# A change to a kernel

A Trainium2 kernel in Tile. Each change is traced through the code before it is run; then its result is given, and at the end why.

## The inputs

From the reference program:

~~~python
D_MODEL = 1024
BATCH = 1
SEQ = 256
DEPTH = 2
CHUNK = 64
N_MIXERS = 2
D_FF = 2816
S5_WIDTH = D_MODEL
S5_GROUP_CH = 16
S5_GROUPS = S5_WIDTH // S5_GROUP_CH
S5_STATE = 64
DT_MIN = 0.001
DT_MAX = 0.1
GMLP_BLOCK = 128
GMLP_WIDTH = D_MODEL
GMLP_HEADS = 8
GMLP_HEAD_CH = GMLP_WIDTH // GMLP_HEADS
DN_ALPHA = (2.0 * DEPTH) ** 0.25
DN_BETA = (8.0 * DEPTH) ** -0.25
LN_EPS = 1e-5
N_S5_LAYERS = (DEPTH + 1) // 2
N_GMLP_LAYERS = DEPTH // 2
kernel_name = "hybrid_s5_gmlp_macaron_deepnorm"
~~~

The reference program's inputs, by name, type and shape:

~~~text
x: float32 [1, 256, 1024]
ln_g: float32 [2, 3, 1024]
ln_b: float32 [2, 3, 1024]
ffn_w_in: float32 [2, 2, 1024, 5632]
ffn_w_out: float32 [2, 2, 2816, 1024]
s5_w_in: float32 [1, 1024, 1024]
s5_a_re: float32 [1, 64, 64]
s5_a_im: float32 [1, 64, 64]
s5_log_dt: float32 [1, 64]
s5_b_re: float32 [1, 64, 64, 16]
s5_b_im: float32 [1, 64, 64, 16]
s5_c_re: float32 [1, 64, 16, 64]
s5_c_im: float32 [1, 64, 16, 64]
s5_d: float32 [1, 1024]
s5_w_glu: float32 [1, 1024, 1024]
s5_b_glu: float32 [1, 1024]
s5_w_out: float32 [1, 1024, 1024]
g_w_in: float32 [1, 1024, 2048]
g_b_in: float32 [1, 2048]
g_ln_g: float32 [1, 1024]
g_ln_b: float32 [1, 1024]
g_w_s: float32 [1, 8, 128, 128]
g_b_s: float32 [1, 8, 128]
g_w_out: float32 [1, 1024, 1024]
~~~

## The kernel

This version passes the check below. Parts that the changes do not touch are left out, as marked.

~~~python
import math
from contextlib import ExitStack
import concourse.bass as bass
import concourse.tile as tile
from concourse import mybir
from concourse.masks import make_identity
from concourse._compat import with_exitstack
F32 = mybir.dt.float32
F32R = mybir.dt.float32r
I32 = mybir.dt.int32
AF = mybir.ActivationFunctionType
ALU = mybir.AluOpType
PSUM = bass.MemoryType.PSUM
P = 128
D = 1024
KD = D // P
SEQ = 256
DFF = 2816
FC = 256
NCH = DFF // FC
ALPHA = math.sqrt(2.0)
EPS = 1e-5
HEADS = 8
PAIRS = 32
CT = 8
T = 4
NS = SEQ // T
TWO_PI = (6.28125, 0.0019350051879882812, 3.019916050561733e-07)
LN2 = (0.693359375, -2.12194440e-4)
ROUND = 1.5 * 2.0 ** 23
SUB = 2048
SUBS = (("ffn", 0, 0), ("s5", 0, 1), ("ffn", 0, 2), ("ffn", 1, 0), ("gmlp", 1, 1), ("ffn", 1, 2))
N_SPLIT = 5
N_RAW = 3
N_Q = 6
PREP_US = 1.4
class Stream:
    def __init__(self, nc, raw_pool, split_pool):
        self.nc, self.raw_pool, self.split_pool = nc, raw_pool, split_pool
        self.specs, self.raws, self.parts = [], {}, {}
        self.n_loaded = self.n_split = self.n_done = 0
        self.background = []
        self.limit = None
        self.early = lambda: None
        self.lazy = False
        self.unfinished = []
    def add(self, *parts):
        self.specs.append(parts)
        return len(self.specs) - 1
    def load(self):
        i = self.n_loaded
        raw = self.raw_pool.tile([P, SUB], F32, tag="raw", name=f"raw{i}")
        for dst, src in self.specs[i]:
            self.nc.sync.dma_start(out=dst(raw), in_=src)
        self.raws[i] = raw
        self.n_loaded += 1
    def next_block(self):
        i = self.n_split
        if i == self.n_loaded:
            self.load()
        raw = self.raws.pop(i)
        hi = self.split_pool.tile([P, SUB], F32R, tag="hi", name=f"hi{i}")
        lo = self.split_pool.tile([P, SUB], F32R, tag="lo", name=f"lo{i}")
        self.parts[i] = (hi, lo)
        self.n_split += 1
        return raw, hi, lo
    def finish(self):
        todo, self.unfinished = self.unfinished, []
        for f in todo:
            f()
    def split(self, pieces=1, eng=None):
        nc = self.nc
        if self.lazy:
# ... lines 74 to 84 left out
    def split_pieces(self, n):
        nc = self.nc
        raw, hi, lo = self.next_block()
        def piece(p):
            s = slice(p * SUB // n, (p + 1) * SUB // n)
            nc.scalar.copy(hi[:, s], raw[:, s])
            nc.vector.tensor_tensor(lo[:, s], raw[:, s], hi[:, s].bitcast(F32), op=ALU.subtract)
        return piece
    def split_slowly(self):
        nc = self.nc
        raw, hi, lo = self.next_block()
        nc.scalar.copy(hi, raw)
        def rest(p):
            s = slice(p, p + SUB // 2)
            nc.vector.tensor_tensor(lo[:, s], raw[:, s], hi[:, s].bitcast(F32), op=ALU.subtract)
            if p and self.n_loaded < len(self.specs):
                self.load()
        return [lambda p=p: rest(p) for p in (0, SUB // 2)]
    def fill(self):
        end = len(self.specs) if self.limit is None else self.limit
        while self.n_loaded < end and self.n_loaded - self.n_split + len(self.unfinished) < N_RAW:
            self.load()
    def tick(self, n=1, pieces=1, eng=None):
        self.finish()
        self.fill()
        while n and self.n_split < len(self.specs) and self.n_split - self.n_done < N_SPLIT:
            self.split(pieces, eng)
            self.fill()
            n -= 1
        if self.background:
            self.background.pop(0)()
    def get(self, i):
        while self.n_split <= i:
            assert self.n_split - self.n_done < N_SPLIT
            self.tick()
        if self.n_split - i <= len(self.unfinished):
            self.finish()
        return self.parts[i]
    def done(self, i):
        self.parts.pop(i)
        self.n_done += 1
@with_exitstack
def hybrid(ctx: ExitStack, tc: tile.TileContext, a: dict, out: bass.AP, subs=SUBS):
    nc = tc.nc
    pool = lambda name, bufs, **kw: ctx.enter_context(tc.tile_pool(name=name, bufs=bufs, **kw))
# ... lines 130 to 133 left out
    g_p = pool("g", 2)
# ... lines 135 to 139 left out
    ident = const.tile([P, P], F32, name="ident")
    make_identity(nc, ident)
    zero = const.tile([P, P], F32R, name="zero")
    nc.gpsimd.memset(zero.bitcast(F32), 0.0)
    mhalf = const.tile([P, 1], F32, name="mhalf")
    nc.gpsimd.memset(mhalf, -0.5)
    h = [const.tile([P, D], F32, name=f"h{t}") for t in range(2)]
    xt = xt_p.tile([P, 2, 2, KD, P], F32R, name="xt")
    xth, xtl = ([xt[:, t, j] for t in range(2)] for j in range(2))
    ws = Stream(nc, raw_p, split_p)
    def transpose_split(src, hi, lo, n, perm=False):
        ps = mm_p.tile([P, 512], F32, tag="mm", name="tps")
        for j in range(n):
            nc.tensor.transpose(ps[:, j * P:(j + 1) * P], src[:, j * P:(j + 1) * P], ident)
        v = ps[:, :n * P].rearrange("p (n t) -> p n t", n=n)
        if perm:
            v = v.rearrange("p n (k t) -> p n t k", t=T)
            hi, lo = (x.rearrange("p n (t k) -> p n t k", t=T) for x in (hi, lo))
        nc.scalar.copy(hi, v)
        nc.vector.tensor_tensor(lo, v, hi.bitcast(F32), op=ALU.subtract)
    def make_xt(t, perm=False, parts=range(2)):
        for g in parts:
            s = slice(4 * g, 4 * g + 4)
            transpose_split(h[t][:, 512 * g:512 * g + 512], xth[t][:, s], xtl[t][:, s], 4, perm)
    def mm3(ps, xh, xl, wh, wl, start, stop):
        nc.tensor.matmul(ps, xh, wh, start=start, stop=False)
        nc.tensor.matmul(ps, xh, wl, start=False, stop=False)
        nc.tensor.matmul(ps, xl, wh, start=False, stop=stop)
    def mm3t(ps, wh, wl, k, start, stop):
        xh, xl = (xt[:, :, j, k] for j in range(2))
        nc.tensor.matmul(ps, wh, xh, start=start, stop=False)
        nc.tensor.matmul(ps, wh, xl, start=False, stop=False)
        nc.tensor.matmul(ps, wl, xh, start=False, stop=stop)
    def load_ln(li, si, eng):
        g = ln_p.tile([P, D], F32, tag="gam", name="gam")
        b = ln_p.tile([P, D], F32, tag="bet", name="bet")
        eng.dma_start(out=g, in_=a["ln_g"][li, si:si + 1, :].broadcast_to([P, D]))
        eng.dma_start(out=b, in_=a["ln_b"][li, si:si + 1, :].broadcast_to([P, D]))
        return g, b
    def rstd_of(mv, eps):
        rstd = st_p.tile([P, 2], F32, tag="rstd", name="rstd")
        nc.gpsimd.tensor_scalar(rstd[:, 0:1], mv[:, 1:2], eps, 1.0, op0=ALU.add, op1=ALU.mult)
        nc.gpsimd.tensor_tensor(rstd[:, 1:2], rstd[:, 0:1], mhalf, op=ALU.pow)
        return rstd[:, 1:2]
    def normalize(dst, src, mv, rstd, g, b):
        for n in range(2):
            s = slice(512 * n, 512 * n + 512)
            nc.vector.scalar_tensor_tensor(src[:, s], in0=src[:, s], scalar=mv[:, 0:1], in1=g[:, s], op0=ALU.subtract, op1=ALU.mult)
        for n in range(2):
            s = slice(512 * n, 512 * n + 512)
            nc.vector.scalar_tensor_tensor(dst[:, s], in0=src[:, s], scalar=rstd, in1=b[:, s], op0=ALU.mult, op1=ALU.add)
    def layernorm_half(t, acc, n, hscale, sums=None):
        if sums is None:
            sums = (ln_p.tile([P, D], F32, tag="r", name="r", bufs=2), st_p.tile([P, 2, 6], F32, tag="bst", name="bst"))
        r, st = sums
        s = slice(512 * n, 512 * n + 512)
        nc.vector.scalar_tensor_tensor(r[:, s], in0=h[t][:, s], scalar=hscale, in1=acc, op0=ALU.mult, op1=ALU.add)
        nc.vector.bn_stats(st[:, n], r[:, s])
        return sums
    def layernorm(t, acc, gb, hscale, eps, sums):
        r, st = layernorm_half(t, acc[1], 1, hscale, sums)
        mv = st_p.tile([P, 2], F32, tag="mv", name="mv")
        nc.vector.bn_aggr(mv, st)
        normalize(h[t], r, mv, rstd_of(mv, eps), *gb)
    def add_cols(w, col, width):
        ids = []
        for kh in range(2):
            src = w[512 * kh:512 * kh + 512, col:col + width].rearrange("(k p) n -> p k n", p=P)
            ids.append(ws.add((lambda raw: raw.rearrange("p (k n) -> p k n", k=4), src)))
        return ids
    def add_rows(w, row):
        src = w[row:row + 256, :].rearrange("(k p) n -> p k n", p=P)
        return ws.add((lambda raw: raw.rearrange("p (k n) -> p k n", k=2), src))
    def in_mm(ids, t, ps, ks):
        for k in ks:
            wh, wl = ws.get(ids[k // 4])
            s = slice(512 * (k % 4), 512 * (k % 4) + 512)
            mm3(ps, xth[t][:, k], xtl[t][:, k], wh[:, s], wl[:, s], k == 0, k == KD - 1)
    def done(ids):
        for i in ids:
            ws.done(i)
    def new_acc():
        return [acc_p.tile([P, 512], F32, tag="acc", name="acc") for _ in range(2)]
# ... lines 223 to 273 left out
    def ffn(ids, li, si, first, last):
# ... lines 275 to 277 left out
        def new_gt(c, m):
            if (c, m) not in gts:
                gts[c, m] = gt_p.tile([P, 2, SEQ], F32R, tag="gt", name="gt")
            return gts[c, m]
        def finish_g():
            while pend:
                c, t, g = pend.pop(0)
                ps = mm_p.tile([P, 2, P], F32, tag="mm", name="tps")
                for m in range(2):
                    nc.tensor.transpose(ps[:, m], g[:, m * P:(m + 1) * P], ident)
                for m in range(2):
                    hi, lo = (new_gt(c, m)[:, j, P * t:P * t + P] for j in range(2))
                    nc.scalar.copy(hi, ps[:, m])
                    nc.vector.tensor_tensor(lo, ps[:, m], hi.bitcast(F32), op=ALU.subtract)
        def in_act(c, t, ps):
            sgg = g_p.tile([P, 2, FC], F32, tag="sgg", name="sgg")
            sg, g = sgg[:, 0], sgg[:, 1]
            nc.scalar.activation(sg, ps[:, :FC], AF.Silu)
            nc.vector.tensor_tensor(g, ps[:, FC:], sg, op=ALU.mult)
            pend.append((c, t, g))
        def step_in(c, t):
            ps = mm_p.tile([P, 512], F32, tag="mm", name="ips")
            in_mm(ids["in"][c], t, ps, range(4))
            if t:
                finish_g()
            ws.tick()
            in_mm(ids["in"][c], t, ps, range(4, KD))
            in_act(c, t, ps)
            if t == 1:
                done(ids["in"][c])
            ws.tick()
        def chunk_in(c):
            for m in range(2):
                ps = mm_p.tile([P, 2, SEQ], F32, tag="mm", name="ips")
# ... lines 312 to 326 left out
        def act_t(c, m, ps):
            sgg = g_p.tile([P, 2, SEQ], F32, tag="sgg", name="sgg")
            sg, g = sgg[:, 0], sgg[:, 1]
            x = new_gt(c, m)
            nc.scalar.activation(sg, ps[:, 0], AF.Silu)
            nc.vector.tensor_tensor(g, ps[:, 1], sg, op=ALU.mult)
            later.append((x, g))
        later = []
        def split_gt():
            while later:
                x, g = later.pop()
                nc.scalar.copy(x[:, 0], g)
                nc.vector.tensor_tensor(x[:, 1], g, x[:, 0].bitcast(F32), op=ALU.subtract)
        def start_in():
            ps = [mm_p.tile([P, 512], F32, tag="mm", name="ips") for _ in range(2)]
# ... lines 342 to 369 left out
        def mm_out(c, t, n, kt, ps):
            gh, gl = (gts[c, kt][:, j, P * t:P * t + P] for j in range(2))
            wh, wl = ws.get(ids["out"][c])
            s = slice(D * kt + 512 * n, D * kt + 512 * n + 512)
            mm3(ps, gh, gl, wh[:, s], wl[:, s], c == 0 and kt == 0, c == NCH - 1 and kt == 1)
        def step_out(c, t):
            if c == 0:
                acc[t] = new_acc()
            for kt in range(2):
                for n in range(2):
                    mm_out(c, t, n, kt, acc[t][n])
            if t == 1:
                ws.done(ids["out"][c])
            split_gt()
            ws.tick()
# ... lines 385 to 394 left out
        ws.lazy = True
# ... lines 396 to 402 left out
        ws.lazy = False
# ... lines 404 to 409 left out
        def mm(j, t, n, kt, ps):
            wh, wl = ws.get(ids[j])
            k = 2 * j + kt
            s = slice(D * kt + 512 * n, D * kt + 512 * n + 512)
            mm3(ps, *operand(k, t), wh[:, s], wl[:, s], k == 0, k == KD - 1)
# ... lines 415 to 421 left out
    def plan_gmlp():
        cols = [add_cols(a["g_w_in"][0], c, 512) for c in (1024, 1536, 0, 512)]
        return cols, [add_rows(a["g_w_out"][0], 256 * b) for b in range(4)]
    def load_gmlp(pool):
        row = lambda ap: ap.broadcast_to([P, ap.shape[-1]])
        b_v = pool.tile([P, D], F32, name="b_v")
        nc.gpsimd.dma_start(out=b_v, in_=row(a["g_b_in"][0:1, D:2 * D]))
        vg = pool.tile([P, D], F32, name="vg")
        nc.gpsimd.dma_start(out=vg, in_=row(a["g_ln_g"][0:1, :]))
        vb = pool.tile([P, D], F32, name="vb")
        nc.gpsimd.dma_start(out=vb, in_=row(a["g_ln_b"][0:1, :]))
        b_u = load_column(pool, a["g_b_in"][0, 0:D], "b_u")
        b_s = pool.tile([P, HEADS, P], F32, name="b_s")
        nc.gpsimd.dma_start(out=b_s.rearrange("p h i -> p (h i)"), in_=row(a["g_b_s"].rearrange("o h i -> o (h i)")))
        w_s = pool.tile([P, HEADS, P], F32, name="w_s")
        nc.gpsimd.dma_start(out=w_s, in_=a["g_w_s"][0].rearrange("h i j -> i h j"))
        w_st = pool.tile([P, HEADS, P], F32, name="w_st")
        return b_v, vg, vb, b_u, b_s, w_s, w_st
    def prepare_gmlp(par):
        w_s, w_st = par[5:]
        for q in range(2):
            ps = mm_p.tile([P, 512], F32, tag="mm", name="wps")
            for j in range(4):
                nc.tensor.transpose(ps[:, j * P:(j + 1) * P], w_s[:, 4 * q + j], ident)
            nc.scalar.copy(w_st[:, 4 * q:4 * q + 4], ps.rearrange("p (h i) -> p h i", h=4))
        nc.gpsimd.memset(w_st[64:128, :, 0:64], 0.0)
    def gmlp(plan, par, pool, li, si, first, last):
        cols, rows = plan
        b_v, vg, vb, b_u, b_s, _, w_st = par
        v = [pool.tile([P, D], F32, name=f"v{t}") for t in range(2)]
        u = [pool.tile([P, SEQ], F32, name=f"u{h}") for h in range(HEADS)]
        def step_v(c, t):
            ps = mm_p.tile([P, 512], F32, tag="mm", name="zps")
            in_mm(cols[c], t, ps, range(4))
            ws.tick()
            in_mm(cols[c], t, ps, range(4, KD))
            if t == 1:
                done(cols[c])
            ws.tick()
            return c, t, ps
        def act_v(c, t, ps):
            z = v[t][:, 512 * c:512 * c + 512]
            nc.vector.tensor_tensor(z, ps, b_v[:, 512 * c:512 * c + 512], op=ALU.add)
            nc.scalar.activation(z, z, AF.Gelu_apprx_tanh)
        def step_u(hd):
            ids = cols[2 + hd // 4]
            ps = mm_p.tile([P, SEQ], F32, tag="mm", name="zps")
            for k in range(KD):
                wh, wl = ws.get(ids[k // 4])
                s = slice(512 * (k % 4) + P * (hd % 4), 512 * (k % 4) + P * (hd % 4) + P)
                mm3t(ps, wh[:, s], wl[:, s], k, k == 0, k == KD - 1)
            nc.scalar.activation(u[hd], ps, AF.Gelu_apprx_tanh, bias=b_u[:, hd:hd + 1])
            if hd % 4 == 3:
                done(ids)
            ws.tick()
        def norm_v(t):
            st = st_p.tile([P, 2, 6], F32, tag="bst", name="bst")
            for n in range(2):
                nc.vector.bn_stats(st[:, n], v[t][:, 512 * n:512 * n + 512])
            mv = st_p.tile([P, 2], F32, tag="mv", name="mv")
            nc.vector.bn_aggr(mv, st)
            normalize(v[t], v[t], mv, rstd_of(mv, EPS), vg, vb)
        def spatial(hd):
            ps = mm_p.tile([P, 2, 2, P], F32, tag="mm", name="sps")
            for j in range(2):
                for t in range(2):
                    nc.tensor.matmul(ps[:, j, t], v[t][:, (hd + j) * P:(hd + j + 1) * P], w_st[:, hd + j], start=True, stop=True)
            for j in range(2):
                us = u[hd + j].rearrange("p (t i) -> p t i", t=2)
                x = g_p.tile([P, 2, P], F32, tag="sgg", name="x")
                nc.vector.tensor_tensor(x, ps[:, j], b_s[:, hd + j].unsqueeze(1).broadcast_to([P, 2, P]), op=ALU.add)
                nc.vector.tensor_tensor(us, us, x, op=ALU.mult)
        gated = []
        def split_g(hd):
            x = (gt_p if hd < 7 else g_p).tile([P, 2, SEQ], F32R, tag="gt" if hd < 7 else "sgg", name="gated")
            nc.scalar.copy(x[:, 0], u[hd])
            nc.vector.tensor_tensor(x[:, 1], u[hd], x[:, 0].bitcast(F32), op=ALU.subtract)
            gated.append(x)
# ... lines 500 to 515 left out
    def load_column(pool, src, name):
        t = pool.tile([P, CT], F32, name=name)
        with nc.allow_non_contiguous_dma(reason="1024 values, transposed"):
            nc.sync.dma_start(out=t, in_=src.rearrange("(j p) -> p j", p=P))
        return t
    def plan_s5():
        cols = [add_cols(a["s5_w_in"][0], c, 512) for c in (0, 512)]
        glu = [add_rows(a["s5_w_glu"][0], 256 * b) for b in range(4)]
        return cols, glu, [add_rows(a["s5_w_out"][0], 256 * b) for b in range(4)]
    def prepare_s5(sm, qp, dram):
        V, G, A = nc.vector, nc.gpsimd, nc.scalar
        MUL, ADD, SUB, MAX, MIN = ALU.mult, ALU.add, ALU.subtract, ALU.max, ALU.min
        small = lambda name: sm.tile([P, PAIRS], F32, tag="sm", name=name, bufs=8)
        both = lambda name: sm.tile([P, 2, PAIRS], F32, tag="pr", name=name, bufs=2)
        big = lambda name, shape: qp.tile(shape, F32, tag="q", name=name)
        over = lambda x, n: x.unsqueeze(len(x.shape)).broadcast_to([*x.shape, n])
        twice = lambda x: x.unsqueeze(1).broadcast_to([x.shape[0], 2, *x.shape[1:]])
        def tt(o, x, y, op, e=V):
            e.tensor_tensor(o, x, y, op=op)
            return o
        def ts(o, x, s1, op0, s2=None, op1=None, e=V):
            if op1 is None:
                s2, op1 = 1.0, MUL
            e.tensor_scalar(o, x, s1, s2, op0=op0, op1=op1)
            return o
        def stt(o, x, s, op0, y, op1):
            V.scalar_tensor_tensor(o, in0=x, scalar=s, in1=y, op0=op0, op1=op1)
            return o
        m4 = sm.tile([P, PAIRS], F32, name="m4")
        val = {}
        res = {"m4": m4, "sm": sm, "rows": dram.tile([CT, P, 2, 4, P], F32, name="rows"), "tc": dram.tile([CT, P, D], F32, name="tc"),
               "k": dram.tile([P, CT * 3 * 32], F32, name="kd"), "cf": dram.tile([P, T, 2 * PAIRS], F32, name="cf")}
        def cmul(o, x, y):
            p, q = both("p"), both("q")
            tt(p, x, twice(y[:, 0]), MUL)
            tt(q, x, twice(y[:, 1]), MUL)
            tt(o[:, 0], p[:, 0], q[:, 1], SUB)
            tt(o[:, 1], p[:, 1], q[:, 0], ADD)
        def loads():
            x = val["raw"] = big("s5a", [PAIRS, 4, P])
            for j, nm in enumerate(("s5_a_re", "s5_a_im")):
                G.dma_start(out=x[:, j], in_=a[nm][0].rearrange("(q g) p -> q (g p)", g=2))
            val["dt2"] = sm.tile([PAIRS, 2], F32, name="dt2")
            G.dma_start(out=val["dt2"], in_=a["s5_log_dt"][0].rearrange("(q g) -> q g", g=2))
            for j, nm in enumerate(("s5_d", "s5_b_glu")):
                G.dma_start(out=x[CT * j:CT * j + CT, 3], in_=a[nm][0].rearrange("(j p) -> j p", p=P))
        def turn_a():
            x = val["raw"]
            A.copy(x[:, 2].rearrange("q (g p) -> q g p", g=2), over(val["dt2"], 64))
            ps = mm_p.tile([P, 512], F32, tag="mm", name="aps")
# ... lines 566 to 575 left out
            dg = sm.tile([P, 2 * CT], F32, name="dg")
# ... lines 577 to 596 left out
        def angle():
            tt(val["ad"], val["aa"], twice(val["dt"]), MUL)
            th, n = val["ad"][:, 1], small("n")
            ts(n, th, 1.0 / (2.0 * math.pi), MUL, ROUND, ADD)
            ts(n, n, -ROUND, ADD)
            for part in TWO_PI:
                stt(th, n, -part, MUL, th, ADD)
            ts(th, th, 3.1415925, MIN, -3.1415925, MAX)
            z = val["zs"][0]
            A.activation(z[:, 0], th, AF.Sin, scale=0.5)
            A.activation(z[:, 1], th, AF.Sin)
# ... lines 608 to 638 left out
        def spread():
            G.dma_start(out=res["cf"], in_=val["cfs"].rearrange("p t r j -> p t (r j)"))
            for t in range(T):
                G.dma_start(out=val["cqs"][32 * t:32 * t + 32].rearrange("p s r j -> p s (r j)"),
                            in_=res["cf"][:, t].rearrange("(s p) x -> p s x", p=32))
            A.copy(val["bf"], val["cf"][T - 1])
        def seed(i):
            z, o = val["zs"][i], val["zs"][i + 1]
            sq, s = (sm.tile([P, *n, PAIRS], F32, tag=f"z{len(n)}", name="zq", bufs=1) for n in ((2,), ()))
            tt(sq, z, z, MUL, G)
            tt(o[:, 0], sq[:, 0], sq[:, 1], SUB, G)
            tt(o[:, 1], z[:, 0], z[:, 1], MUL, G)
            ts(o[:, 1], o[:, 1], 2.0, MUL, e=G)
            tt(sq, o, o, MUL, G)
            tt(s, sq[:, 0], sq[:, 1], ADD, G)
            ts(s, s, -0.5, MUL, 1.5, ADD, e=G)
            tt(o, o, twice(s), MUL, G)
        def base_table(level):
            if level == 0:
                val["base"] = ln_p.tile([P, 2, PAIRS, 16], F32, tag="gam", name="base")
# ... lines 659 to 664 left out
            t = sm.tile([P, 256], F32, tag="fm", name="bt", bufs=2)[:, 0:PAIRS * L].rearrange("p (q k) -> p q k", k=L)
            tt(oc, c, zc, MUL, G)
            tt(t, s, zn, MUL, G)
            tt(oc, oc, t, SUB, G)
            tt(os, c, zn, MUL, G)
            tt(t, s, zc, MUL, G)
            tt(os, os, t, ADD, G)
        def table(r, level):
            q = slice(8 * r, 8 * r + 8)
            if level == 4:
                val["tb"] = big("tb", [P, 2, 8, NS])
                A.copy(val["tb"][:, :, :, 0:16], val["base"][:, :, q])
            L, z, tb = 1 << level, val["zs"][level + 2], val["tb"]
            x = ln_p.tile([P, 2, 2, 8, 32], F32, tag="r", name="tx", bufs=2)[:, :, :, :, 0:L]
            for j in range(2):
                tt(x[:, j], tb[:, :, :, 0:L], twice(over(z[:, j, q], L)), MUL)
            tt(tb[:, 0, :, L:2 * L], x[:, 0, 0], x[:, 1, 1], SUB)
            tt(tb[:, 1, :, L:2 * L], x[:, 0, 1], x[:, 1, 0], ADD)
            if level == 5:
                for i in range(2):
                    nc.sync.dma_start(out=res["tc"][2 * r + i, :, 0:512].rearrange("p (j x) -> p j x", j=2),
                                in_=tb[:, :, 4 * i:4 * i + 4].rearrange("p j q k -> p j (q k)"))
        def load_b(part):
            bq = val["bq", part] = big("bq", [P, 2, 8, 4, 16])
            for j, nm in enumerate(("s5_b_re", "s5_b_im")):
                src = a[nm][0].rearrange("(q g) (b p) c -> g b p q c", g=2, b=2)
                for sq in range(4):
                    nc.sync.dma_start(out=bq[0:32, j, :, sq], in_=src[sq // 2, sq % 2][:, 8 * part:8 * part + 8])
        def copy_b(part, n):
            bq = val["bq", part]
            A.copy(bq[n:2 * n], bq[0:n])
        def clear_rows():
            val["s"] = ln_p.tile([P, 8, 4, 2, 16], F32, tag="bet", name="s")
            G.memset(val["s"], 0.0)
        def b_rows(j, part):
            h = slice(8 * part, 8 * part + 8)
            prod = ln_p.tile([P, 2, 8, 4, 16], F32, tag="r", name="prod", bufs=2)
            for i in range(2):
                tt(prod[:, i], val["bq", part][:, i], over(val["cq"][:, i ^ j, h], 16), MUL)
            for g in range(2):
                x = slice(2 * g, 2 * g + 2)
                tt(val["s"][:, :, x, g], prod[:, 0, :, x], prod[:, 1, :, x], (SUB, ADD)[j])
        def b_turn(j, part):
            w = big("w", [P, 8, P])
            V.transpose(w.rearrange("p j s -> p (j s)"), val["s"].rearrange("p j s g c -> p (j s g c)"))
            nc.sync.dma_start(out=res["rows"][2 * part:2 * part + 2, :, j].rearrange("t p q s -> p t q s"),
                        in_=w.rearrange("p (t q) s -> p t q s", t=2))
        def b_load():
            b = val["b"] = big("b", [P, 2, PAIRS, 16])
            for j, nm in enumerate(("s5_b_re", "s5_b_im")):
                nc.sync.dma_start(out=b[:, j], in_=a[nm][0].rearrange("(q g) p c -> (g p) q c", g=2))
        def pads(j):
            if j < 2:
                x = qp.tile([P, 2, PAIRS, 2, 16], F32, tag="c", name=f"cm{j}", bufs=2)
                val["c", 0, j], val["c", 1, j] = x[:, 0], x[:, 1]
                res["c", j] = x.rearrange("p d q g c -> p d q (g c)")
                G.memset(x, 0.0)
            else:
                val["bar"] = [ln_p.tile([P, PAIRS, 2, 16], F32, tag="r", name=f"bar{j}", bufs=2) for j in range(2)]
                for x in val["bar"]:
                    G.memset(x, 0.0)
        def pad(dst, src):
            for g in range(2):
                s = slice(64 * g, 64 * g + 64)
                A.copy(dst[s, :, g], src[s])
        def product(j, x, y, dst, signs):
            if "pq" not in val:
                val["pq"] = ln_p.tile([P, 2, PAIRS, 16], F32, tag="gam", name="pq")
            pq = val["pq"]
            tt(pq[:, 0], x[:, j], over(y[:, 0], 16), MUL)
            tt(pq[:, 1], x[:, 1 - j], over(y[:, 1], 16), MUL)
            tt(pq[:, 0], pq[:, 0], pq[:, 1], signs[j])
            pad(dst, pq[:, 0])
        def b_bar(j):
            product(j, val["b"], val["bf"], val["bar"][j], (SUB, ADD))
        def c_load(j):
            if j == 0:
                val["cz"] = big("cz", [P, 2, 16, 32])
            src = a[("s5_c_re", "s5_c_im")[j]][0].rearrange("(r e g) c (b p) -> g b e c r p", e=2, g=2, b=2)
            for sq in range(4):
                for e in range(2):
                    r = 32 * sq + 16 * e
                    nc.sync.dma_start(out=val["cz"][r:r + 16, j], in_=src[sq // 2, sq % 2, e])
        def c_turn():
            cc = val["cc"] = big("cc", [P, 2, PAIRS, 16])
            V.transpose(cc.rearrange("p j q c -> p (j q c)"), val["cz"].rearrange("p j r c -> p (j r c)"))
            A.mul(cc[:, 1], cc[:, 1], -1.0)
            for j in range(2):
                pad(val["c", 0, j], cc[:, j])
        def c_lam(d, j):
            if d > 1:
                val["c", d, j] = big("cl", [P, PAIRS, 2, 16])
                G.memset(val["c", d, j], 0.0)
            product(j, val["cc"], val["lam"][d], val["c", d, j], (ADD, SUB))
            if d > 1:
                s = 512 + 256 * (d - 2) + 128 * j
                nc.sync.dma_start(out=res["tc"][:, :, s:s + 128].rearrange("t p x -> p t x"),
                            in_=val["c", d, j].rearrange("p (t q) g c -> p t (q g c)", t=CT))
        def k_products(d):
            if d == 0:
                val["k"] = ln_p.tile([P, CT, 3, 32], F32, tag="bet", name="k")
            n = 2 if d == 0 else 1
            ps = mm_p.tile([P, CT, n, 32], F32, tag="mm", name="kps")
            for ct in range(CT):
                for j in range(2):
                    for q in range(4):
                        c = res["c", j] if d == 0 else val["c", d, j].rearrange("p q g c -> p q (g c)").unsqueeze(1)
                        nc.tensor.matmul(ps[32 * q:32 * q + 32, ct], val["bar"][j][:, 4 * ct + q].rearrange("p g c -> p (g c)"),
                                         c[:, :, 4 * ct + q], start=j == 0, stop=j == 1, tile_position=(0, 32 * q))
            A.copy(val["k"][:, :, d:d + n], ps)
            if d == 2:
                G.dma_start(out=res["k"], in_=val["k"].rearrange("p t d c -> p (t d c)"))
        work = []
        def add(first, cost, f, *args):
            work.append((first, cost, lambda: f(*args)))
        loads()
        ws.early = turn_a
        add(1, 2.4, lambda: exp(val["ldt"], "dt"))
        add(2, 1.0, angle)
        add(3, 2.4, lambda: exp(val["ad"][:, 0], "mag"))
        add(2, 0, load_b, 0)
        add(4, 1.3, lambdas)
# ... lines 787 to 796 left out
        for part in range(4):
            for j in range(2):
                add(10, 1.9, b_rows, j, part)
                add(10, 1.3, b_turn, j, part)
                if late:
                    add(10, 0, *late.pop(0))
                if part < 3:
                    add(10, 0, copy_b, part + 1, (32, 64)[j])
# ... lines 805 to 822 left out
        def tick():
            credit[0] = min(credit[0] + PREP_US, 1.5 * PREP_US)
            while work and work[0][0] <= ticks[0] and (credit[0] > 0.0 or work[0][1] == 0):
                _, cost, f = work.pop(0)
                credit[0] -= cost
                f()
            ticks[0] += 1
            if work:
                ws.background.insert(0, tick)
        ws.background.append(tick)
        return res
    def s5(plan, res, qp, li, si, first, last):
        cols, glu, rows = plan
        V, G = nc.vector, nc.gpsimd
        MUL, ADD, SUB = ALU.mult, ALU.add, ALU.subtract
        y = [ln_p.tile([P, 4, SEQ], F32, tag="r", name="y", bufs=2) for _ in range(2)]
        uu = [qp.tile([P, 16, 2, NS // 2], F32, tag="q", name="uu") for _ in range(2)]
        w = [qp.tile([P, 2, 4, P], F32, tag="q", name="w") for _ in range(2)]
        tcs = [qp.tile([P, D], F32, tag="q", name="tc") for _ in range(2)] + [ln_p.tile([P, D], F32, tag="gam", name="tc")]
        fm = [res["sm"].tile([P, 4, NS], F32, tag="fm", name="fm", bufs=2) for _ in range(2)]
        for x in fm:
            G.memset(x[:, :, 0:1], 0.0)
        buf, pend = {}, []
        def buffers():
            buf["yps"] = [mm_p.tile([P, 512], F32, tag="mm", name="yps")[:, 0:SEQ] for _ in range(2)]
        def early_buffers():
            t = [gt_p.tile([P, 2, 4, NS], F32, tag="gt", name="rot") for _ in range(7)]
            buf.update(p=t[0:2], v=t[2], s=t[3], o=t[4:6], h=t[6],
                       pps=[mm_p.tile([P, 2, 4, NS], F32, tag="mm", name="pps") for _ in range(2)])
        def step(c, t, mid=lambda: None):
            ps = acc_p.tile([P, 512], F32, tag="acc", name="ups")
            in_mm(cols[c], t, ps, range(4))
            mid()
            in_mm(cols[c], t, ps, range(4, KD))
            ut = g_p.tile([P, 512], F32, tag="sgg", name="ut")
            nc.scalar.copy(ut, ps)
            V.transpose(uu[c][:, :, t], ps.rearrange("p (q c) -> p q c", c=32))
            pend.append((c, t, ut))
            if t == 1:
                done(cols[c])
        def turn_u():
            c, t, ut = pend.pop(0)
            ps = acc_p.tile([P, 4, P], F32, tag="acc", name="tu")
            for j in range(4):
                nc.tensor.transpose(ps[:, j], ut[:, P * j:P * j + P], ident)
            dst = y[c].rearrange("p j (t h k) -> p j t h k", t=T, h=2)[:, :, :, t]
            nc.scalar.copy(dst, ps.rearrange("p j (t k) -> p j t k", t=T))
        def load_w(ct):
            nc.sync.dma_start(out=w[ct % 2], in_=res["rows"][ct])
        def load_tc(ct):
            nc.sync.dma_start(out=tcs[ct % 3], in_=res["tc"][ct])
        def factors(ct):
            m = res["m4"][:, 4 * ct:4 * ct + 4].unsqueeze(2).broadcast_to([P, 4, NS - 1])
            nc.scalar.copy(fm[ct % 2][:, :, 1:NS], m)
        def inject(ct):
            factors(ct)
            ps = buf["pps"][ct % 2]
            for j in range(2):
                for q in range(4):
                    rhs = uu[ct // 4][:, 4 * (ct % 4) + q].rearrange("p h k -> p (h k)")
                    nc.tensor.matmul(ps[:, j, q], w[ct % 2][:, j, q], rhs, start=True, stop=True)
        def turned(dst, src, ct):
            tab = tcs[ct % 3][:, 0:512].rearrange("p (j q k) -> p j q k", j=2, q=4)
            for j in range(2):
                V.tensor_tensor(dst[j], src, tab[:, j].unsqueeze(1).broadcast_to([P, 2, 4, NS]), op=MUL)
        def sums(dst, src, ops):
            c, s = src
            for j in range(2):
                x, z = (c[:, 0], s[:, 1]) if j == 0 else (c[:, 1], s[:, 0])
                G.tensor_tensor(dst[:, j], x, z, op=ops[j])
        def scan(ct):
            f = fm[ct % 2].rearrange("p q k -> p (q k)")
            for j in range(2):
                x, z = (buf[n][:, j].rearrange("p q k -> p (q k)") for n in "sv")
                V.tensor_tensor_scan(x, f, z, 0.0, op0=MUL, op1=ADD)
        def read_out(ct):
            x = buf["h"]
            ps = buf["yps"][ct % 2].rearrange("p (t k) -> p t k", t=T)
            u = y[ct // 4][:, ct % 4].rearrange("p (t k) -> p t k", t=T)
            c2 = tcs[ct % 3][:, 512:D].rearrange("p (d j q c) -> p d j q c", d=2, j=2, q=4)
            qs = [slice(32 * q, 32 * q + 32) for q in range(4)]
            for j in range(2):
                for q in range(4):
                    nc.tensor.matmul(ps[qs[q], T - 1], res["c", j][:, 0, 4 * ct + q], x[:, j, q], start=j == 0, stop=j == 1,
                                     tile_position=(0, 32 * q))
            for d in range(T - 1):
                for q in range(4):
                    nc.tensor.matmul(ps[qs[q], d:T - 1], kd[qs[q], ct, d], u[qs[q], 0:T - 1 - d], start=d == 0, stop=False,
                                     tile_position=(32 * q, 32 * q))
            for t in range(T - 1):
                for j in range(2):
                    for q in range(4):
                        c = res["c", j][:, 1, 4 * ct + q] if t == 0 else c2[:, t - 1, j, q]
                        nc.tensor.matmul(ps[qs[q], t, 1:NS], c, x[:, j, q, 0:NS - 1], start=False, stop=t == T - 2 and j == 1,
                                         tile_position=(0, 32 * q))
        def activate(ct):
            yc = y[ct // 4][:, ct % 4]
            V.scalar_tensor_tensor(yc, in0=yc, scalar=res["d"][:, ct:ct + 1], in1=buf["yps"][ct % 2], op0=MUL, op1=ADD)
            nc.scalar.activation(yc, yc, AF.Gelu_apprx_tanh)
            nc.scalar.copy(yx(ct, 0), yc.rearrange("p (t k) -> p t k", t=2))
        def yx(ct, j):
            return xt[:, :, j, ct]
        def split_y(ct):
            yc = y[ct // 4][:, ct % 4]
            G.tensor_tensor(yx(ct, 1), yc.rearrange("p (t k) -> p t k", t=2), yx(ct, 0).bitcast(F32), op=SUB)
        acc = []
        def open_gate():
            for _ in range(4):
                x = acc_p.tile([P, 2, 256], F32, tag="acc", name="gacc")
                nc.tensor.matmul(x.rearrange("p n t -> p (n t)"), zero, zero.unsqueeze(1).broadcast_to([P, 4, P]), start=True, stop=False)
                acc.append(x)
        def gate(ct, heads=range(CT)):
            wh, wl = ws.get(glu[ct // 2])
            yh, yl = (yx(ct, j) for j in range(2))
            for n in heads:
                s = slice(D * (ct % 2) + P * n, D * (ct % 2) + P * n + P)
                o = acc[n // 2][:, n % 2]
                nc.tensor.matmul(o, wh[:, s], yh, start=False, stop=False)
                nc.tensor.matmul(o, wh[:, s], yl, start=False, stop=False)
                nc.tensor.matmul(o, wl[:, s], yh, start=False, stop=ct == CT - 1 and n % 2 == 1)
            if ct % 2 and n == CT - 1:
                ws.done(glu[ct // 2])
        def half(n):
            return (buf["p"][0], buf["p"][1], buf["v"], buf["s"])[n // 2][:, n % 2].rearrange("p q k -> p (q k)")
        def tanh(n):
            nc.scalar.activation(half(n), acc[n // 2][:, n % 2], AF.Tanh, bias=res["bg"][:, n:n + 1], scale=0.5)
        def finish(n):
            x = half(n)
            z = buf["o"][n % 2][:, 0].rearrange("p q k -> p (q k)")
            V.scalar_tensor_tensor(z.rearrange("p (k t) -> p t k", t=T), in0=x.rearrange("p (t k) -> p t k", t=T), scalar=1.0,
                                   in1=y[n // 4][:, n % 4].rearrange("p (t k) -> p t k", t=T), op0=ADD, op1=MUL)
            z = z.rearrange("p (t k) -> p t k", t=2)
            if n < 3:
                V.tensor_copy(yx(n, 0), z)
            else:
                nc.scalar.copy(yx(n, 0), z)
            V.tensor_tensor(yx(n, 1), z, yx(n, 0).bitcast(F32), op=SUB)
        ws.limit = glu[-1] + 1
        for ct in range(2):
            load_w(ct)
        for ct in range(2):
            load_tc(ct)
        step(0, 0)
        step(1, 0)
        turn_u()
        make_xt(1, True)
        turn_u()
        step(0, 1)
        def start():
            early_buffers()
            inject(0)
            load_w(2)
            turned(buf["p"], buf["pps"][0], 0)
            sums(buf["v"], buf["p"], (ADD, SUB))
            turn_u()
            scan(0)
            turned(buf["o"], buf["s"], 0)
            sums(buf["h"], buf["o"], (SUB, ADD))
        step(1, 1, start)
        kd = ln_p.tile([P, CT, 3, 32], F32, tag="bet", name="kd")
        nc.sync.dma_start(out=kd.rearrange("p t d c -> p (t d c)"), in_=res["k"])
        load_tc(2)
        later = []
        slow = lambda: later.extend(ws.split_slowly())
        rest = lambda i: later.pop(0)() if later and i else None
        slow()
        buffers()
        for i in range(CT + 2):
            if i + 1 < CT:
                inject(i + 1)
            if i + 3 < CT:
                load_w(i + 3)
            if i == 1:
                turn_u()
                open_gate()
            if 0 < i < CT:
                turned(buf["p"], buf["pps"][i % 2], i)
            rest(i)
            if i == CT:
                gate(i - 2, range(CT // 2))
            if 0 <= i - 1 < CT:
                read_out(i - 1)
                if i + 2 < CT:
                    load_tc(i + 2)
            if 0 <= i - 2 < CT:
                gate(i - 2, range(CT // 2 if i == CT else 0, CT))
            if 0 < i < CT:
                sums(buf["v"], buf["p"], (ADD, SUB))
            if 0 < i < CT:
                scan(i)
            if i == CT - 1:
                activate(i - 1)
                split_y(i - 1)
            if 0 < i < CT:
                turned(buf["o"], buf["s"], i)
                sums(buf["h"], buf["o"], (SUB, ADD))
            if 0 <= i - 1 < CT and i != CT - 1:
                activate(i - 1)
                split_y(i - 1)
            rest(i)
            if i in (0, 1, 2, 3, 4, 5, 7):
                slow()
        while later:
            rest(1)
        ws.limit = None
        for n in range(CT):
            tanh(n)
        for n in range(CT):
            finish(n)
        gb = load_ln(li, si, nc.gpsimd)
        close_mixer(rows, li, si, lambda k, t: (xth[t][:, k], xtl[t][:, k]), gb, 2 * ALPHA, 4 * EPS, last)
    next_kind = {x[1:]: y[0] for x, y in zip(subs, subs[1:])}
    with tc.manual_schedule():
        plans = []
        for n, (kind, li, si) in enumerate(subs):
            if kind == "ffn":
                plans.append(plan_ffn(li, si // 2, n == 0))
            elif kind == "gmlp":
                plans.append(plan_gmlp())
            else:
                plans.append(plan_s5())
        kinds = [k for k, _, _ in subs]
        for n in range(2):
            s = slice(512 * n, 512 * n + 512)
            nc.sync.dma_start(out=h[0][:, s], in_=a["x"][0, 0:P, s])
        if kinds[0] != "ffn":
            nc.sync.dma_start(out=h[1], in_=a["x"][0, P:2 * P, :])
        ws.fill()
        if kinds[0] != "ffn":
            make_xt(0, kinds[0] == "s5")
        stack = None
        for n, (kind, li, si) in enumerate(subs):
            first, last = n == 0, n == len(subs) - 1
            nxt = kinds[n + 1] if kind == "ffn" and not last else kind
            if nxt != "ffn":
                if stack is None:
                    stack = ExitStack()
                    if nxt == "gmlp":
                        gm = stack.enter_context(tc.tile_pool(name="gm", bufs=1))
                        par = load_gmlp(gm)
                        ws.background += [lambda: None] * 12 + [lambda: prepare_gmlp(par)]
                    else:
                        sm = stack.enter_context(tc.tile_pool(name="sm", bufs=1))
                        qp = stack.enter_context(tc.tile_pool(name="qp", bufs=N_Q))
                        dr = stack.enter_context(tc.tile_pool(name="dr", bufs=1, space=bass.MemoryType.DRAM))
                        res = prepare_s5(sm, qp, dr)
            if kind == "s5" or kind == "gmlp":
                while ws.background:
                    ws.background.pop(0)()
            if kind == "ffn":
                ffn(plans[n], li, si, first, last)
            elif kind == "gmlp":
                gmlp(plans[n], par, gm, li, si, first, last)
            else:
                s5(plans[n], res, qp, li, si, first, last)
            if kind != "ffn":
                stack.close()
                stack = None
_INS = ["x", "ln_g", "ln_b", "ffn_w_in", "ffn_w_out", "s5_w_in", "s5_a_re", "s5_a_im", "s5_log_dt", "s5_b_re", "s5_b_im",
        "s5_c_re", "s5_c_im", "s5_d", "s5_w_glu", "s5_b_glu", "s5_w_out", "g_w_in", "g_b_in", "g_ln_g", "g_ln_b",
        "g_w_s", "g_b_s", "g_w_out"]
def kernel(**inputs):
# ... lines 1085 to 1089 left out
    for name in _INS:
        v = _np.ascontiguousarray(inputs[name])
        arrays[f"in_{name}"] = v
        aps[name] = nc.dram_tensor(f"in_{name}", v.shape, mybir.dt.from_np(v.dtype), kind="ExternalInput").ap()
    out = nc.dram_tensor("out_0", (1, SEQ, D), F32, kind="ExternalOutput").ap()
    with tile.TileContext(nc) as tc:
        hybrid(tc, aps, out)
    r = _run(nc, [arrays], core_ids=[0])
    return r.results[0]["out_0"]
~~~

## The check

Each version is built for the chip and then run in the instruction-level simulator with its race detector on. The run must end, and the outputs must be finite and agree with the reference within bounds. A version can fail by a data race, a semaphore race, a deadlock, NaN or inf, wrong values, a read of memory that it has not written, or a refusal by the build. The simulator fills memory that was never written with NaN and refuses most reads of bytes that still belong to an earlier tile. Tile gives a tile its slot at its first write; tiles of one tag take their slots in the order in which the code first writes them, while other ready work may be reordered; a deadlock over slots is found when the kernel is built.

## Change 1, to the kernel above

~~~diff
--- before.py
+++ after.py
@@ -847,12 +847,13 @@
             buf["yps"] = [mm_p.tile([P, 512], F32, tag="mm", name="yps")[:, 0:SEQ] for _ in range(2)]
         def early_buffers():
             t = [gt_p.tile([P, 2, 4, NS], F32, tag="gt", name="rot") for _ in range(7)]
-            buf.update(p=t[0:2], v=t[2], s=t[3], o=t[4:6], h=t[6],
+            buf.update(p=t[0:2], v=[t[2]], s=t[3], o=t[4:6], h=t[6],
                        pps=[mm_p.tile([P, 2, 4, NS], F32, tag="mm", name="pps") for _ in range(2)])
-        def step(c, t, mid=lambda: None):
+        def begin(c, t):
             ps = acc_p.tile([P, 512], F32, tag="acc", name="ups")
             in_mm(cols[c], t, ps, range(4))
-            mid()
+            return c, t, ps
+        def end(c, t, ps):
             in_mm(cols[c], t, ps, range(4, KD))
             ut = g_p.tile([P, 512], F32, tag="sgg", name="ut")
             nc.scalar.copy(ut, ps)
@@ -869,13 +870,13 @@
             nc.scalar.copy(dst, ps.rearrange("p j (t k) -> p j t k", t=T))
         def load_w(ct):
             nc.sync.dma_start(out=w[ct % 2], in_=res["rows"][ct])
-        def load_tc(ct):
-            nc.sync.dma_start(out=tcs[ct % 3], in_=res["tc"][ct])
+        def load_tc(ct, half):
+            s = slice(512 * half, 512 * half + 512)
+            nc.sync.dma_start(out=tcs[ct % 3][:, s], in_=res["tc"][ct, :, s])
         def factors(ct):
             m = res["m4"][:, 4 * ct:4 * ct + 4].unsqueeze(2).broadcast_to([P, 4, NS - 1])
             nc.scalar.copy(fm[ct % 2][:, :, 1:NS], m)
         def inject(ct):
-            factors(ct)
             ps = buf["pps"][ct % 2]
             for j in range(2):
                 for q in range(4):
@@ -893,7 +894,7 @@
         def scan(ct):
             f = fm[ct % 2].rearrange("p q k -> p (q k)")
             for j in range(2):
-                x, z = (buf[n][:, j].rearrange("p q k -> p (q k)") for n in "sv")
+                x, z = (b[:, j].rearrange("p q k -> p (q k)") for b in (buf["s"], buf["v"][ct % 2]))
                 V.tensor_tensor_scan(x, f, z, 0.0, op0=MUL, op1=ADD)
         def read_out(ct):
             x = buf["h"]
@@ -943,7 +944,7 @@
             if ct % 2 and n == CT - 1:
                 ws.done(glu[ct // 2])
         def half(n):
-            return (buf["p"][0], buf["p"][1], buf["v"], buf["s"])[n // 2][:, n % 2].rearrange("p q k -> p (q k)")
+            return (buf["p"][0], buf["p"][1], buf["v"][0], buf["s"])[n // 2][:, n % 2].rearrange("p q k -> p (q k)")
         def tanh(n):
             nc.scalar.activation(half(n), acc[n // 2][:, n % 2], AF.Tanh, bias=res["bg"][:, n:n + 1], scale=0.5)
         def finish(n):
@@ -957,73 +958,79 @@
             else:
                 nc.scalar.copy(yx(n, 0), z)
             V.tensor_tensor(yx(n, 1), z, yx(n, 0).bitcast(F32), op=SUB)
+        def forward(ct):
+            turned(buf["p"], buf["pps"][ct % 2], ct)
+            sums(buf["v"][ct % 2], buf["p"], (ADD, SUB))
+        def back(ct):
+            turned(buf["o"], buf["s"], ct)
+            sums(buf["h"], buf["o"], (SUB, ADD))
+        later = []
+        slow = lambda: later.extend(ws.split_slowly())
+        def rest(n):
+            for _ in range(min(n, len(later))):
+                later.pop(0)()
         ws.limit = glu[-1] + 1
         for ct in range(2):
             load_w(ct)
         for ct in range(2):
-            load_tc(ct)
-        step(0, 0)
-        step(1, 0)
-        turn_u()
+            load_tc(ct, 0)
+        end(*begin(0, 0))
+        x = begin(1, 0)
         make_xt(1, True)
         turn_u()
-        step(0, 1)
-        def start():
-            early_buffers()
-            inject(0)
-            load_w(2)
-            turned(buf["p"], buf["pps"][0], 0)
-            sums(buf["v"], buf["p"], (ADD, SUB))
-            turn_u()
-            scan(0)
-            turned(buf["o"], buf["s"], 0)
-            sums(buf["h"], buf["o"], (SUB, ADD))
-        step(1, 1, start)
+        slow()
+        end(*begin(0, 1))
+        end(*x)
+        early_buffers()
+        inject(0)
+        load_w(2)
+        rest(2)
+        factors(0)
+        forward(0)
+        turn_u()
+        slow()
+        x = begin(1, 1)
+        inject(1)
+        load_w(3)
+        turn_u()
+        rest(2)
+        end(*x)
+        buf["v"].append(g_p.tile([P, 2, 4, NS], F32, tag="sgg", name="rot"))
         kd = ln_p.tile([P, CT, 3, 32], F32, tag="bet", name="kd")
         nc.sync.dma_start(out=kd.rearrange("p t d c -> p (t d c)"), in_=res["k"])
-        load_tc(2)
-        later = []
-        slow = lambda: later.extend(ws.split_slowly())
-        rest = lambda i: later.pop(0)() if later and i else None
-        slow()
+        for ct in range(2):
+            load_tc(ct, 1)
+        load_tc(2, 0)
         buffers()
+        pieces = (2, 1, 1, 1, 1, 1, 1, 2, 2, 0)
         for i in range(CT + 2):
-            if i + 1 < CT:
-                inject(i + 1)
-            if i + 3 < CT:
-                load_w(i + 3)
-            if i == 1:
-                turn_u()
-                open_gate()
-            if 0 < i < CT:
-                turned(buf["p"], buf["pps"][i % 2], i)
-            rest(i)
-            if i == CT:
-                gate(i - 2, range(CT // 2))
+            if not later and pieces[i]:
+                slow()
             if 0 <= i - 1 < CT:
                 read_out(i - 1)
                 if i + 2 < CT:
-                    load_tc(i + 2)
+                    load_tc(i + 2, 1)
+            if i + 2 < CT:
+                inject(i + 2)
+                if i + 4 < CT:
+                    load_w(i + 4)
+            if i == 0:
+                turn_u()
+                open_gate()
             if 0 <= i - 2 < CT:
-                gate(i - 2, range(CT // 2 if i == CT else 0, CT))
-            if 0 < i < CT:
-                sums(buf["v"], buf["p"], (ADD, SUB))
-            if 0 < i < CT:
+                gate(i - 2)
+            if i + 1 < CT:
+                factors(i + 1)
+                forward(i + 1)
+            if i < CT:
                 scan(i)
-            if i == CT - 1:
+                back(i)
+                if i + 3 < CT:
+                    load_tc(i + 3, 0)
+            if 0 <= i - 1 < CT:
                 activate(i - 1)
                 split_y(i - 1)
-            if 0 < i < CT:
-                turned(buf["o"], buf["s"], i)
-                sums(buf["h"], buf["o"], (SUB, ADD))
-            if 0 <= i - 1 < CT and i != CT - 1:
-                activate(i - 1)
-                split_y(i - 1)
-            rest(i)
-            if i in (0, 1, 2, 3, 4, 5, 7):
-                slow()
-        while later:
-            rest(1)
+            rest(pieces[i])
         ws.limit = None
         for n in range(CT):
             tanh(n)
~~~

### Trace

1. Hunks in order.
 a. `early_buffers`: `buf["v"]` becomes the list `[t[2]]`. `step` splits into `begin` (tag "acc", k 0..3) and `end` (k 4..7, tag "sgg").
 b. `load_tc(ct, half)` moves columns 512*half .. 512*half+511 of `tcs[ct % 3]`. `inject` loses `factors`.
 c. `scan` reads `buf["v"][ct % 2]`; `half` reads `buf["v"][0]`.
 d. New helpers `forward` and `back`; `rest(n)` pops up to n items of `later`.
 e. Prologue: tables 0 and 1 get half 0; the order is (0,0), begin (1,0), (0,1), end (1,0), `inject(0)`, `forward(0)`, begin (1,1), `inject(1)`, end (1,1). An "sgg" tile is appended to `buf["v"]`. Half 1 of tables 0 and 1 and half 0 of table 2 are loaded.
 f. Loop: split schedule by `pieces`, `inject(i + 2)`, `forward(i + 1)`, `scan(i)`, `back(i)`, with half-loads at two places.

2. Is `pend` still consumed in order? Pushes: (0,0), (0,1), (1,0), (1,1). Pops: after `make_xt`, after `forward(0)`, after `inject(1)`, and at i = 0. Each pop follows its push, and `dst` comes from the popped c and t. `inject(0)` and `inject(1)` use `uu[0]`, whose two t halves were written by `end` of (0,0) and (0,1). `inject(4)` runs at i = 2 with `uu[1]`, complete after `end(*x)` of (1,1). Closed.

3. Does "sgg" (`g_p = pool("g", 2)`) hold? Up to two tiles are pending: B for (0,1) and C for (1,0), after A was consumed. D for (1,1) follows the pops of B and C. The appended tile is first written by `sums(buf["v"][1], ...)` in `forward(1)` at i = 0, beside D, which `turn_u()` consumes in that trip. Two slots suffice. Its shape [P,2,4,64] is 2 KiB per partition, equal to the other "sgg" tiles. Closed by the two slots.

4. Are `v` indices and factors right? `forward(1)` writes v[1], `forward(2)` writes v[0] at i = 1 after `scan(0)` at i = 0. `scan(7)` reads v[1], written at i = 6. `factors(0)` precedes the loop; `factors(i + 1)` writes `fm[(i + 1) % 2]` at trip i before `scan(i)`, which reads the other one. `factors(2)` at i = 1 follows `scan(0)`. Column 0 of each `fm` keeps its memset. `half` for n = 4, 5 uses v[0], whose last reader was `scan(6)`. Closed.

5. PSUM: `inject(i + 2)` writes `pps[i % 2]`, last read by `forward(i)` in trip i - 1. The two `yps` tiles alternate: `read_out(i - 1)` writes `yps[(i - 1) % 2]`, whose former content was read by `activate(i - 3)` in trip i - 2. Tile orders these per tensor. Two `pps` and two `yps` are the same four "mm" tiles as before. `w`: `load_w(i + 4)` refills slot i % 2 straight after `inject(i + 2)` read it. Closed on written order.

6. Split blocks: the early `slow()` comes before `end(*x)` asks for `cols[1][1]`. If that block were not yet split, or still sat in `unfinished`, its `lo` would be read before it is written. How many blocks are split on entry depends on the ffn tail, partly left out, so that stays open. If `n_split` stands at `glu[0]`, the calls come to 2 before the loop plus trips 0, 1, 3, 5, 7, 8, eight in all: four `glu` and four `rows`. Live counts: four `cols` plus `glu[0]` = 5; at i = 3, four `glu` plus `rows[0]` = 5; at i = 5, after `glu[0]` is done, 5; at i = 8, `glu[3]` plus four `rows` = 5. This agrees with `N_SPLIT = 5`. `pieces` drains every pair: 2; 1+1; 1+1; 1+1; 2; 2. The counts show no failure.

7. Table halves: half 0 is read by `turned` (`tcs[ct % 3][:, 0:512]`), half 1 by `read_out` (`c2 = tcs[ct % 3][:, 512:D]`). Half 0: tables 0, 1 and 2 before the loop, then `load_tc(i + 3, 0)` at i = 0..4 for 3..7, each after `back(i)` used slot i % 3. All eight are present and ordered. Closed for half 0.

8. Half 1: is each table loaded before its `read_out`? Before the loop, `for ct in range(2): load_tc(ct, 1)` covers 0 and 1; the next line is `load_tc(2, 0)`, half 0 only. Inside the loop the sole half-1 load is `load_tc(i + 2, 1)`, guarded by `if 0 <= i - 1 < CT:`.
 - i = 0: -1 fails the guard, so table 2 is not loaded.
 - i = 1: `read_out(0)`, then `load_tc(3, 1)` into slot 0.
 - i = 2: `read_out(1)`, then `load_tc(4, 1)` into slot 1.
 - i = 3: `read_out(2)` reads slot 2, and only then does `load_tc(5, 1)` write slot 2.
 - i = 5: the last load is table 7, slot 1.
 The set is 0, 1, 3, 4, 5, 6, 7; table 2 is missing.

9. Does another line write those columns? `tcs[2]` is `ln_p.tile([P, D], F32, tag="gam", name="tc")`, new in `s5`. Only `load_tc` writes `tcs`; the old `load_tc(2)` carried all 1024 columns. The writes before `read_out(2)` on this tile are `load_tc(2, 0)` and, at i = 2, `load_tc(5, 0)`, both to columns 0..511. Columns 512..1023 are bytes never written through this tile; `base` and `pq` used the "gam" tag before it, so a slot may still carry their bytes.

10. Is the read really made? In `read_out(2)`, for t = 1 and 2 the operand is `c2[:, t - 1, j, q]`, with all j and q, so all of columns 512..1023 feed TensorE as the stationary operand. In the loop `for t in range(T - 1)`, only t = 0 uses `res["c", j]`. No guard skips ct = 2. An ordering edge cannot help, since there is no writer; the later `load_tc(5, 1)` follows the read. The fault is certain on every schedule.

11. Weighing: the certain fault is `read_out(2)` reading the unloaded second half of table 2. The simulator would meet either fresh NaN or bytes of an earlier "gam" tile, and the read itself is the first fault, ahead of any NaN in the output. The split-state question of step 6 is only possible, and would be of the same kind. No slot cycle or space refusal follows from the printed lines. The forecast is a read of memory that was never written in this tile.

Verdict before the run: it reads memory that it has not written, or goes out of bounds (chance of passing: 3 in 100).

### Result

The version read memory that it had not written, or went out of bounds.

~~~text
RuntimeError: Attempt to read data for sbuf tensor tc_2532 (id: 285) accessed memory that's potentially conflicting with
  - gam_2377 (line 174, id: 257)
~~~

## Trying a fix

Steps 8 to 10 found this: `tc_2532` is `tcs[2]`, and the refused bytes are its unloaded columns 512 to 1023, still owned by `gam_2377` (line 174). Half 1 of table 2 must be loaded before `read_out(2)`; beside `load_tc(2, 0)` the slot is certainly free.

~~~diff
--- before.py
+++ after.py
@@ -1002,4 +1002,5 @@
             load_tc(ct, 1)
         load_tc(2, 0)
+        load_tc(2, 1)
         buffers()
         pieces = (2, 1, 1, 1, 1, 1, 1, 2, 2, 0)
~~~

Both halves of table 2 now precede `read_out(2)`, and `load_tc(5, 1)` still follows that read, so all eight tables get both halves. The line adds one transfer but no tile and no PSUM use. The build already accepted the slots, and the run got past the early splits of step 6. What remains is a fault in trips after the stop, such as the late split blocks or the final reuse of `v[0]`; the recount shows none. Chance of passing: 90 in 100.

The patched version passed the check.

The pass confirms that the missing second half of table 2 was the fault. The patch cures it: the added load fills columns that no line filled before `read_out(2)`, gives up no part of the change, and no other printed table load lacks a half. It does not settle how many blocks are split when `s5` begins, which rests on left-out lines. The patched version was not run on a chip.

## Why change 1 failed

The check's rule decides the case: most reads are refused while their bytes still belong to an earlier tile, and this read by a matmul is one of them. In the kernel before the change, `load_tc(2)` moved all 1024 columns in one transfer, so a table could not be half present. On a chip (not run) the matmuls for t = 1 and 2 of ct = 2 would use leftover bytes, so the sums would be wrong.

The trace in hindsight. Steps 8 to 10 decided it. One detail of step 3 is false: not every "sgg" tile is 2 KiB, since `x` in `spatial` is [P, 2, P] in F32, 1 KiB per partition; slots are sized to the largest tile of a tag, so its conclusion stands. Step 9 offered `base` and `pq` as possible earlier owners; the message names a `gam` tile instead, that of `load_ln` (line 174), on the same tag. Step 6 rested on left-out lines for the split count at entry; the patched version leaves the split schedule unchanged and passes, so the check met no fault there. The eight calls and the live counts of 5 recount correctly.

To carry over. When one load is cut into parts issued at different points of a software pipeline, list for each part every index loaded by the prologue and by the guarded loop, compare that list with the indices read, and see that each load comes before its read. A loop load of `i + 2` that first runs at i = 1 leaves index 2 to the prologue.
